# A change to a kernel

A Trainium2 kernel in raw Bass. Each change is traced through the code before it is run; then its result is given, and at the end why.

## The inputs

From the reference program:

~~~python
D_MODEL = 1024
BATCH = 1
SEQ = 256
DEPTH = 1
GRID_W = 64
CTX_LEN = 256
RMS_EPS = 1e-6
SHORT_CONV = 3
D_HYENA = 512
HYENA_ORDER = 2
HYENA_EMB_BANDS = 16
HYENA_EMB_DIM = 1 + 2 * HYENA_EMB_BANDS
HYENA_FILTER_HIDDEN = 64
HYENA_DECAY_TARGET = 1e-2
HYENA_MIN_DECAY = math.log(HYENA_DECAY_TARGET) / 1.5
HYENA_MAX_DECAY = math.log(HYENA_DECAY_TARGET) / 0.3
MLSTM_HEADS = 4
MLSTM_HEAD_DIM = 128
D_MLSTM = MLSTM_HEADS * MLSTM_HEAD_DIM
MLSTM_CHUNK = 128
N_BRANCHES = 2
HY_COLS = (HYENA_ORDER + 1) * D_HYENA
ML_COLS = 4 * D_MLSTM
GATE_COLS = 4 * MLSTM_HEADS
MERGE_COLS = N_BRANCHES * D_MODEL
ML_START = HY_COLS
GATE_START = ML_START + ML_COLS
MERGE_START = GATE_START + GATE_COLS
D_IN_PROJ = MERGE_START + MERGE_COLS
N_EXPERTS = 16
EC_CAPACITY_FACTOR = 2
D_FF_EXPERT = 2 * D_MODEL
DEPTH_2 = 2
HEAD_DIM = 64
ATTN_GROUPS = ((128, 1), (512, 4), (2048, 16))
N_GROUPS = len(ATTN_GROUPS)
HEADS_PER_GROUP = 6
N_ATTN_HEADS = N_GROUPS * HEADS_PER_GROUP
def setup_inputs(seed=0):
    out = dict(first_inputs(seed))
    for name, value in second_inputs(seed + 1).items():
        if name != "x":
            out[name + "_2"] = value
    return out
def setup_inputs(seed=0):
    import zlib
    import numpy as np
    out = dict(_drawn_inputs(seed))
    spreads = {}
    factors = {'b_ada': 3.164,
     'norm_mix_g': 8.0,
     'norm_ffn_g': 38.953,
     'hy_f_b1': 8.0,
     'hy_f_w2': 2.803,
     'hy_f_b2': 7.081,
     'hy_f_w3': 2.897,
     'ml_norm_g': 64.0,
     'rel_bias_2': 8.0,
     'b_in_2': 8.0,
     'ctx': 8.0,
     'c_ctx': 8.0,
     'b_in': 4.856,
     'ml_conv': 8.0,
     'w_branch_ml': 2.889,
     'final_norm_g': 2.704}
    for name, (base, spread) in spreads.items():
        noise = np.random.default_rng([zlib.crc32(name.encode()), seed]).standard_normal(out[name].shape)
        drawn = base * np.exp(spread * noise) if base else spread * noise
        out[name] = __import__('jax').numpy.asarray(drawn.astype(out[name].dtype))
    for name, factor in factors.items():
        out[name] = (out[name] * factor).astype(out[name].dtype)
    return out
~~~

## The kernel

This version passes the check below. Parts that the changes do not touch are left out, as marked.

~~~python
from contextlib import ExitStack
import numpy as np
import concourse.bass as bass
from concourse import mybir
F32 = mybir.dt.float32
F32R = mybir.dt.float32r
ACT = mybir.ActivationFunctionType
ALU = mybir.AluOpType
AX = mybir.AxisListType
P = 128
T = 256
D = 1024
KD = D // P
# ... lines 14 to 25 left out
EXPERTS, CAP, FF = 16, 32, 2048
NFFT = 511
EPS = 1e-6
BIG = 1e4
AH, AD, NG = 18, 64, 3
# ... lines 31 to 36 left out
ALPHA = (2 * DEPTH_2) ** 0.25
LN_EPS = 1e-5
NEG = -1e30
C_ADA, C_NMIX, C_NFFN, C_BIN, C_BMERGE = 0, 48, 56, 64, 92
D_HYC, D_MLC, D_MLG, D_C, D_CC, D_HSKIP = 0, 36, 60, 64, 72, 80
E_QKA, E_QKR, E_GG = 0, 18, 34
QKR_AT = (3, 3, 2, 0, 0, 0)
VR_AT = (0, 0, 0, 2, 1, 1)
AHEAD = 2
class Units:
    def __init__(self):
        self.first, self.engine, self.count, self.per = {}, [], [], {"A": 0, "V": 0}
    def add(self, name, n, engines="V"):
        self.first[name] = len(self.engine)
        for i in range(n):
            e = engines[i % len(engines)]
            self.per[e] += 1
            self.engine.append(e)
            self.count.append(self.per[e])
    def add_pairs(self, name, n):
        self.add(name, 2 * n, "V")
        for i in range(n):
            u = self.at(name, 2 * i)
            self.count[u], self.count[u + 1] = self.count[u + 1], self.count[u]
    def freed_before(self, u, v):
        for w in range(u + 1, v):
            if self.engine[w] == self.engine[u]:
                self.count[w] -= 1
        self.count[u] = self.count[v] - 1
    def at(self, name, i=0):
        return self.first[name] + i
def norm_units(units, name, turned, early):
    units.add(name, 3, "V")
    if turned:
        units.add(f"{turned}.0", 2, "V")
    units.add(f"{name}.last", 1, "V")
    units.freed_before(units.at(name, early), units.at(f"{name}.last"))
    if turned:
        units.add(f"{turned}.1", 2, "V")
def layer_units(units, l):
    if l == 0:
        units.add(f"xT{l}.0", 2, "V")
        units.add(f"xT{l}.1", 2, "V")
    units.add(f"va{l}", 6, "V")
# ... lines 81 to 194 left out
def kernel_program(nc, a, k, out):
    U = plan_units()
    with ExitStack() as ctx:
        def sb(name, cols, rows=P):
            return ctx.enter_context(nc.sbuf_tensor(name + "_sb", [rows, cols], F32))
        def sem(name):
            return ctx.enter_context(nc.semaphore(name))
        bank = [ctx.enter_context(nc.psum_tensor(f"bank{i}", [P, 512], F32)) for i in range(8)]
        arena_r = {}
        with ExitStack() as places:
            def part_tensor(name, cols):
                return places.enter_context(nc.sbuf_tensor(name + "_parts", [P, cols], F32R))
# ... lines 207 to 221 left out
        sm = sb("sm", 640)
# ... lines 223 to 237 left out
        x3 = x[:].rearrange("p (t d) -> p t d", t=2)
# ... lines 239 to 287 left out
        fnorm = region(16048, D)
        acc = region(21552, 2, D)
        sgs = region(23616, 2, P)
        sgT = region(23872, T)
# ... lines 292 to 295 left out
        ysb = region(26152, T)
# ... lines 297 to 306 left out
        va = region(4608, 2, AH * AD)
# ... lines 308 to 326 left out
        hTp = tuple(v.rearrange("p k t -> p (k t)").rearrange("p (k s t) -> p k s t", k=KD // 2, s=2)
# ... lines 328 to 470 left out
        halves, half_at, n_part = [], {}, 0
# ... lines 472 to 517 left out
        def halves_by(name, i=0):
            return sum(h[2] <= U.at(name, i) for h in halves)
# ... lines 520 to 526 left out
        def part(n, hi, t=ring_r):
# ... lines 528 to 537 left out
        def wait_emptied(eng, name, n=None):
            last = {}
# ... lines 540 to 550 left out
        def _(sp):
# ... lines 552 to 566 left out
            for n, (parts, last) in enumerate(slots):
                if n >= RING:
                    if n == S_OUT:
                        sp.wait_ge(s["unit_done"], U.at("bc5", 1) + 1)
                        for h in range(2):
                            sp.dma_start(part(N_PRE + h, 0, arena),
                                         by_k(a["w_out"][0])[:, 4 * h:4 * h + 4, 512:D]).then_inc(s["out_landed"], 16)
                    sp.wait_ge(s["unit_done"], slots[n - RING][1] + 1)
                load(n, parts)
                if n == S_ADA[0, 1]:
                    sp.dma_start(win.rearrange("p a b c -> p (a b c)"), k["win"]).then_inc(s["win_landed"], 16)
                    sp.dma_start(x3, a["x"][0].rearrange("(t p) d -> p t d", p=P)).then_inc(s["x_landed"], 16)
# ... lines 579 to 592 left out
            sp.wait_ge(s["unit_done"], U.at("out1.last") + 1)
            for j in (7, 8, 9):
                expert_load(0, j, place_of(j))
            wait_emptied(sp, "out1.last")
# ... lines 597 to 604 left out
            for j in range(11, 2 * PER_EXPERT):
                sp.wait_ge(s["slots_used"], (EXPERTS - 2) * PER_EXPERT + place_of(j) - XRING + 3)
                expert_load(EXPERTS - 2 + j // PER_EXPERT, j % PER_EXPERT, place_of(j))
            for n, (src, _, _, _) in enumerate(halves):
                if n < RING:
                    sp.wait_ge(s["slots_used"], EXPERTS * PER_EXPERT - XRING + len(first_place) + EXPERT_RING[n] + 1)
                elif halves[n - RING][3]:
                    sp.wait_ge(s["slots_used"], EXPERTS * PER_EXPERT + halves[n - RING][3])
# ... lines 613 to 615 left out
                for l in range(DEPTH_2):
                    i = n - half_at["va", l] - RING
                    if n == (RING - 1 if l == 0 else half_at["ff", 0] + RING + 3):
                        if l == 0:
                            sp.wait_ge(s["slots_used"], EXPERTS * PER_EXPERT)
# ... lines 621 to 633 left out
                    if n == half_at["mixo", l] + RING - 1:
                        for dst, w in ((ln1[:, 0], "ln1_g_2"), (ln1[:, 1], "ln1_b_2")):
                            sp.dma_start(dst, spread_row(a[w], l * D, D)).then_inc(s["ln1_landed"], 16)
                    if n == half_at["ff", l] + RING:
                        for dst, w in ((ln2[:, 0], "ln2_g_2"), (ln2[:, 1], "ln2_b_2")):
                            sp.dma_start(dst, spread_row(a[w], l * D, D)).then_inc(s["ln2_landed"], 16)
            for i in range(4):
                t, h = divmod(i, 2)
                sp.wait_ge(s["y_ready"], i + 1)
                sp.dma_start(out[0, t * P:(t + 1) * P, 512 * h:512 * h + 512],
                             x3[:, t, 512 * h:512 * h + 512]).then_inc(s["out_saved"], 16)
# ... lines 645 to 647 left out
        def _(pool):
# ... lines 649 to 680 left out
            for n in range(len(halves)):
                pool.wait_ge(s["hi_ready"], n + 1)
                low, high = half(n, ring_r)
                g.tensor_tensor(low, half(n)[0], high.bitcast(F32), ALU.subtract).then_inc(s["lo_ready"], 1)
        @block.scalar
        def _(act):
            A = nc.scalar
            chain = [0]
            def link(ins):
                chain[0] += 1
                ins.then_inc(s["act_step"], 1)
                act.wait_ge(s["act_step"], chain[0])
            def take(name, i=0):
                u = U.at(name, i)
                assert U.engine[u] == "A", name
                act.wait_ge(s["unit_done"], u + 1)
                return bank[u % 8]
            def give(ins):
                ins.then_inc(s["freed_act"], 1)
            def root(k, dst, src):
                act.wait_ge(s["var_ready"], k)
                A.activation(dst, src, ACT.Sqrt).then_inc(s["sqrt_ready"], 1)
# ... lines 703 to 842 left out
            for h in range(HEADS):
# ... lines 844 to 847 left out
                for t in range(2):
                    b = take(f"inter{h}.{t}")
                    if h:
                        act.wait_ge(s["freed_dve"], U.count[U.at(f"num{h - 1}.{t}")])
# ... lines 852 to 868 left out
            root(2, sm[:, 40:48], sm[:, 32:40])
# ... lines 870 to 886 left out
            root(3, sm[:, 8:10], sm[:, 4:6])
# ... lines 888 to 890 left out
            def expert(e, last=False):
                act.wait_ge(s["slots_used"], e * PER_EXPERT + 4)
                A.activation(sact, bank[0][:], ACT.Silu).then_inc(s["a_read"], 1)
                if last:
                    return
                act.wait_ge(s["slots_used"], e * PER_EXPERT + 12)
                A.copy(ysb, bank[0][:, 0:T]).then_inc(s["y_evac"], 1)
            with act.Fori(0, EXPERTS - 1) as e:
                expert(e)
            expert(EXPERTS - 1, True)
            high_made = [0]
            def high_parts(count):
                for n in range(high_made[0], min(count, len(halves))):
# ... lines 904 to 911 stand in the diff
                return take(name, i)
            def set_aside(name, i, c=None):
                high_parts(halves_by(name, 2 * i + 1) + AHEAD)
                for j in range(2):
                    u, n = U.at(name, 2 * i + j), folds[0]
                    folds[0] += 1
# ... lines 918 to 920 left out
                    A.activation(spare[:, n % 3], bank[u % 8][:, T:2 * T], ACT.Identity,
                                 bias=0.0 if c is None else colC[:, c + j:c + j + 1]).then_inc(s["spared"], 1)
            def take_folded(name, i=0, c=None):
# ... lines 924 to 926 left out
                act.wait_ge(s["folded"], folds[0])
                return bank[u % 8]
            def next_root(n):
                nroot[0] += 1
                root(nroot[0], sm[:, 8:8 + n], sm[:, 0:n])
            def high_x(name, t):
                for i in range(2):
                    u = U.at(f"{name}.{t}", i)
                    act.wait_ge(s["unit_done"], u + 1)
                    A.copy(hTp[i][:, :, 0, t * P:(t + 1) * P],
                           bank[u % 8][:].rearrange("p (k t) -> p k t", k=4)).then_inc(s["x_hi"], 1)
            def norm_root(t):
                nroot[0] += 1
# ... lines 940 to 955 stand in the diff
                    def softmax_exp():
                        act.wait_ge(s["sc_ready"], HPG * l + j + 1)
                        A.activation(sc[:, 0:3], sc[:, 0:3], ACT.Exp, bias=sm[:, 58:59], accum_out=sm[:, 60:61])
                        A.activation(sc[:, 3:9], sc[:, 3:9], ACT.Exp, bias=sm[:, 59:60],
                                     accum_out=sm[:, 61:62]).then_inc(s["exp_done"], 1)
# ... lines 961 to 974 left out
                for i in range(8):
                    b = take_folded(f"gr{l}.{i}", 0, l * P + E_GG + 2 * i)
                    if i >= 2:
                        act.wait_ge(s["freed_dve"], U.count[U.at(f"yrT{l}.{i - 2}")])
                    give(A.activation(gtmp[:, i % 2], b[:], ACT.Silu))
                high_parts(halves_by(f"mixA{l}", 3) + AHEAD)
# ... lines 981 to 987 stand in the diff
                for i in range(2, NF // 2):
                    b = take_folded(f"ffg{l}.{i}")
                    if i < 4:
                        act.wait_ge(s["freed_dve"], U.count[U.at(f"ffun{l}", i - 2)])
                    else:
                        act.wait_ge(s["freed_dve"], U.count[U.at(f"ffu{l}.{i - 2}")])
                    give(A.activation(gtmp[:, i % 2], b[:], ACT.Silu))
                    set_aside(f"ffu{l}.{i}", 0)
                high_parts(halves_by(f"down{l}.last") + AHEAD)
                norm_parts(f"xT{l + 1}" if l < DEPTH_2 - 1 else None)
        @block.vector
        def _(dve):
            V = nc.vector
            chain = [0]
            def link(ins):
                chain[0] += 1
                ins.then_inc(s["dve_step"], 1)
                dve.wait_ge(s["dve_step"], chain[0])
            def take(name, i=0):
                u = U.at(name, i)
                assert U.engine[u] == "V", name
                dve.wait_ge(s["unit_done"], u + 1)
                return bank[u % 8]
            def give(ins):
                ins.then_inc(s["freed_dve"], 1)
            def tt(o, i0, i1, op=ALU.mult):
                return V.tensor_tensor(o, i0, i1, op)
            def stt(o, i0, sc, i1, op0, op1):
                return V.scalar_tensor_tensor(o, i0, sc, i1, op0, op1)
            def inv_root(k, var, rt, inv):
                dve.wait_ge(s["sqrt_ready"], k)
                link(V.reciprocal(inv, rt))
            give(V.tensor_copy(colB[:, 0:80], take("pack_b")[:, 0:80]))
            dve.wait_ge(s["freed_dve"], U.count[U.at("pack_b")])
            dve.sem_inc(s["cols_ready"], 1)
            def sine_arg(b, col, dst, tmp):
# ... lines 1024 to 1026 left out
                link(V.tensor_scalar(tmp, dst, 1 / (2 * np.pi), magic, ALU.mult, ALU.add))
# ... lines 1028 to 1035 left out
            dve.sem_inc(s["freed_dve"], 1)
# ... lines 1037 to 1044 left out
            dve.sem_inc(s["freed_dve"], 1)
            bn = sm[:, 64:64 + 48].rearrange("p (t h c) -> p t h c", t=4, h=2)
# ... lines 1047 to 1084 left out
            dve.wait_ge(s["freed_dve"], U.count[U.at("reltab")])
            dve.sem_inc(s["rel_ready"], 1)
            ada_row(0, 3)
            def ada_columns(batch):
# ... lines 1089 to 1092 left out
                dve.wait_ge(s["freed_dve"], U.count[U.at(f"adacol{batch}", 3)])
# ... lines 1094 to 1124 left out
            tt(hx_pair[1], modulated, hx_pair[0].bitcast(F32), ALU.subtract).then_inc(s["x_split"], 1)
# ... lines 1126 to 1137 left out
            def conv(k, dst, wc, stride, rows, last_unit):
                dve.wait_ge(s["freed_act"], U.count[last_unit])
# ... lines 1140 to 1167 left out
            tt(hc_pair[1], modulated, hc_pair[0].bitcast(F32), ALU.subtract).then_inc(s["c_split"], 1)
            gate_weights = w_gate[:].rearrange("p (k c) -> p k c", k=KD)
            link(V.tensor_copy(wg_pair[0], gate_weights))
            tt(wg_pair[1], gate_weights, wg_pair[0].bitcast(F32), ALU.subtract).then_inc(s["wg_split"], 1)
# ... lines 1172 to 1184 left out
            dve.sem_inc(s["freed_dve"], 1)
# ... lines 1186 to 1194 left out
            dve.wait_ge(s["freed_dve"], U.count[U.at("crow", 1)])
# ... lines 1196 to 1203 left out
            dve.wait_ge(s["freed_dve"], U.count[U.at("xrow", 1)])
# ... lines 1205 to 1214 left out
            dve.sem_inc(s["freed_dve"], 1)
# ... lines 1216 to 1225 left out
            for first, sums in ((0, folded_z), (4, folded_x)):
# ... lines 1227 to 1229 left out
                tt(late, late, early, ALU.subtract).then_inc(s["z_folded"], 1)
# ... lines 1231 to 1241 left out
            dve.sem_inc(s["freed_dve"], 1)
            def w_distance(h):
# ... lines 1244 to 1257 left out
                dve.sem_inc(s["freed_dve"], 1)
            for h in range(HEADS):
# ... lines 1260 to 1266 left out
                for t in range(2):
                    b = take(f"num{h}.{t}")
                    dve.wait_ge(s["freed_act"], U.count[U.at(f"inter{h}.{t}")])
                    give(tt(NUM[:, t, h], b[:, 0:258].rearrange("p (d c) -> p d c", d=2), tmpB[:, t], ALU.add))
            def spectrum(o):
# ... lines 1272 to 1275 left out
                if o:
                    wait_emptied(dve, "hT")
                    link(V.tensor_copy(yb_pair[0], YB))
                    tt(yb_pair[1], YB, yb_pair[0].bitcast(F32), ALU.subtract).then_inc(s["yb_split"], 1)
                    dve.wait_ge(s["unit_done"], U.at("yo0", 1) + 1)
                for f in range(2):
# ... lines 1282 to 1289 left out
                    dve.wait_ge(s["freed_dve"], U.count[U.at(f"uf{o}", 2 * f + 1)])
                dve.sem_inc(s["y_spec"], 1)
            spectrum(0)
            dve.wait_ge(s["freed_dve"], U.count[U.at("num3.1")])
# ... lines 1294 to 1313 left out
            for i in range(2):
# ... lines 1315 to 1322 left out
                dve.wait_ge(s["freed_dve"], U.count[U.at("yo0", i)])
# ... lines 1324 to 1337 left out
            for i in range(2):
                b = take("yo1", i)[:].rearrange("p (c s t) -> p c s t", c=2, s=2)
                c = slice(2 * i, 2 * i + 2)
# ... lines 1341 to 1348 left out
                link(tt(b[:, :, 1], b[:, :, 1], terms[:, :, 1], ALU.subtract))
                V.tensor_copy(high[:, :, P:T], b[:, :, 0])
                link(V.tensor_copy(high[:, :, P - 1::-1], b[:, :, 1]))
                tt(low[:, :, P:T], b[:, :, 0], high[:, :, P:T].bitcast(F32), ALU.subtract)
                tt(low[:, :, P - 1::-1], b[:, :, 1], high[:, :, P - 1::-1].bitcast(F32), ALU.subtract).then_inc(s["z_split"], 1)
                dve.wait_ge(s["z_split"], i + 1)
                dve.sem_inc(s["freed_dve"], 1)
            for c in range(2, 4):
                gated_branch(c)
            for c in range(4):
# ... lines 1359 to 1363 left out
                tt(low, b, high.bitcast(F32), ALU.subtract).then_inc(s["merged_ready"], 1)
                dve.wait_ge(s["merged_ready"], c + 1)
                dve.sem_inc(s["freed_dve"], 1)
# ... lines 1367 to 1371 left out
            for i in range(4):
                n, t = divmod(i, 2)
                u = U.at("out1", i) if i < 3 else U.at("out1.last")
                b = take("out1", i) if i < 3 else take("out1.last")
                dve.wait_ge(s["freed_dve"], U.count[u] - 1)
                link(tt(mtmp[:, 2], b[:], bc2[:, 512 * n:512 * n + 512]))
                v = x3[:, t, 512 * n:512 * n + 512]
                give(tt(v, v, mtmp[:, 2], ALU.add))
# ... lines 1380 to 1395 stand in the diff
            link(ins)
            dve.sem_inc(s["freed_dve"], 1)
            link(V.tensor_reduce(sm[:, 24:26], affn, AX.X, ALU.max))
            link(tt(affn, affn, sm[:, 24:26].unsqueeze(2).broadcast_to([P, 2, 16]), ALU.subtract))
            dve.sem_inc(s["soft_arg"], 1)
            dve.wait_ge(s["aff_exp"], 1)
# ... lines 1402 to 1406 left out
            dve.wait_ge(s["freed_dve"], U.count[U.at("affT")])
            def select(e):
                tt(aff1, affT, ident[0:16, bass.ds(e, 1)].broadcast_to([16, T])).then_inc(s["row_masked"], 1)
                dve.wait_ge(s["row_spread"], e + 1)
                row = bank[3][:, T:2 * T]
                for t in range(2):
                    own = affn[:, t, bass.ds(e, 1)]
                    V.tensor_scalar(rjunk[0][:, t], row, own, 0.0, ALU.is_gt, ALU.add, accum_out=rank[:, 0, t:t + 1])
                    ins = V.scalar_tensor_tensor(rjunk[1][:, t], row, own, ltmask[:, t], ALU.is_equal, ALU.mult,
# ... lines 1416 to 1420 left out
                for t in range(2):
                    ins = V.tensor_scalar(sel[:, t], iota, rank[:, 0, t:t + 1], sm[:, 12 + t:13 + t], ALU.is_equal, ALU.mult)
                ins.then_inc(s["sel_ready"], 1)
            def gathered_tokens(e):
                dve.wait_ge(s["gathered"], e + 1)
                got = bank[1][:, 0:T].rearrange("p (d c) -> p d c", d=KD)
# ... lines 1427 to 1429 left out
            def gated_selection(e):
                dve.wait_ge(s["sel_ready"], e + 1)
                for t in range(2):
                    ins = V.tensor_scalar(sgs[:, t].rearrange("p (g c) -> p g c", g=4),
                                          iota.unsqueeze(1).broadcast_to([P, 4, CAP]),
                                          rank[:, 0, t:t + 1], affn[:, t, bass.ds(e, 1)], ALU.is_equal, ALU.mult)
# ... lines 1436 to 1440 left out
            V.memset(acc, 0.0).then_inc(s["acc_done"], 1)
            def expert(e, last=False):
                if not last:
# ... lines 1444 to 1446 left out
                tt(hact, bank[1][:], sact).then_inc(s["hact"], 1)
                dve.wait_ge(s["sg_turned"], e + 1)
                V.tensor_copy(sgT, bank[3][:, 0:T]).then_inc(s["sgT_evac"], 1)
                if not last:
                    gated_selection(e + 1)
                dve.wait_ge(s["hT_turned"], e + 1)
                V.tensor_copy(hTs.rearrange("p c t -> p (c t)"), bank[2][:]).then_inc(s["hT_evac"], 1)
                if not last:
                    gathered_tokens(e + 1)
                if last:
                    dve.wait_ge(s["acc_done"], EXPERTS)
                    wait_emptied(dve, "bc5")
                    for t in range(2):
                        link(tt(acc[:, t], acc[:, t], bc5))
                        link(tt(x3[:, t], x3[:, t], acc[:, t], ALU.add))
                    for g in range(4):
                        rows_ = slice(32 * g, 32 * g + 32)
                        ins = V.tensor_copy(gate_rows[rows_], bc5[rows_, g * T:(g + 1) * T])
                    link(ins)
                    dve.wait_ge(s["slots_used"], EXPERTS * PER_EXPERT)
                    tt(ysb, bank[0][:, 0:T], gate_rows).then_inc(s["y_evac"], 1)
                dve.wait_ge(s["scat_done"], e + 1)
                dve.wait_ge(s["acc_done"], e + 1)
                if last:
                    return
                for n in range(4):
                    o = acc[:, :, n * T:(n + 1) * T]
                    ins = tt(o, bank[4 + n][:].rearrange("p (t d) -> p t d", t=2), o, ALU.add)
                ins.then_inc(s["acc_done"], 1)
# ... lines 1476 to 1501 stand in the diff
                    c, t = order[i]
                    b = held[c, t] = take(name, i) if i < 3 else take(f"{name}.last")
                    link(stt(b[:], x3[:, t, 512 * c:512 * c + 512], ALPHA, b[:], ALU.mult, ALU.add))
                    return V.bn_stats(bn[:, t, c], b[:])
                def normed(t, ins):
                    nonlocal signalled
                    link(ins)
                    link(V.bn_aggr(sm[:, 24 + 2 * t:26 + 2 * t], bn[:, t].rearrange("p h c -> p (h c)")))
                    dve.sem_inc(s["var_ready"], 1)
                    nroot[0] += 1
                    if t == 0:
                        dve.wait_ge(landed_sem, landed_count)
                    for c in range(2):
                        b = held[c, t][:]
                        ins = stt(b, b, sm[:, 24 + 2 * t:25 + 2 * t], w[:, 0, 512 * c:512 * c + 512], ALU.subtract, ALU.mult)
                    link(ins)
                    inv_root(nroot[0], sm[:, 25 + 2 * t:26 + 2 * t], sm[:, 8 + t:9 + t], sm[:, 16 + t:17 + t])
                    for c in range(2):
                        ins = stt(x3[:, t, 512 * c:512 * c + 512], held[c, t][:], sm[:, 16 + t:17 + t],
                                  w[:, 1, 512 * c:512 * c + 512], ALU.mult, ALU.add)
# ... lines 1522 to 1524 left out
                        dve.sem_inc(s["freed_dve"], 1)
# ... lines 1526 to 1530 left out
                if early == 2:
                    summed(2)
                if turned:
                    low_x(turned, 0, n0)
                normed(1, summed(3))
                if turned:
# ... lines 1537 to 1548 stand in the diff
            def fold(name, i, outs=None):
                b = bank[U.at(name, 2 * i) % 8]
                for j in range(2):
                    n, v = folds[0], bank[U.at(name, 2 * i + j) % 8]
                    folds[0] += 1
                    dve.wait_ge(s["spared"], n + 1)
                    dst = outs[:, j] if outs is not None else b[:, j * T:(j + 1) * T]
                    tt(dst, v[:, 0:T], spare[:, n % 3], ALU.add).then_inc(s["folded"], 1)
                dve.wait_ge(s["folded"], folds[0])
                return b
            def fold_first(name, i):
                b = fold(name, i)
                dve.sem_inc(s["freed_dve"], 1)
# ... lines 1562 to 1569 stand in the diff
                    for t in range(2):
                        b = take(f"va{l}", 2 * i + t)
                        give(tt(va[:, t, 512 * i:512 * i + wd], b[:, 0:wd], vbias_a[:, 512 * i:512 * i + wd], ALU.add))
                for i in range(9):
                    fold(f"qka{l}", i, qka[:, 2 * i:2 * i + 2])
                    dve.sem_inc(s["freed_dve"], 2)
                def attention_out(j):
                    b = take(f"attn{l}.{j}")
                    for t in range(2):
                        ins = V.tensor_scalar(ya[:, t, j * AD:(j + 1) * AD], b[:, t * AD:(t + 1) * AD], sm[:, 62 + t:63 + t], None, ALU.mult)
                    give(ins)
                relg = relB.rearrange("p (g j) t -> p g j t", g=NG)
                for j in range(HPG):
# ... lines 1583 to 1585 left out
                    else:
                        dve.wait_ge(s["freed_dve"], U.count[U.at(f"va{l}", 5)])
# ... lines 1588 to 1590 left out
                    give(stt(sc[:, 0:3], b0[:, 0:384].rearrange("p (g t) -> p g t", g=3), scale, relg[:, :, j, P:T], ALU.mult, ALU.add))
                    give(stt(c1[:, 0:2], b1[:].rearrange("p (g t) -> p g t", g=2), scale, relg[:, 0:2, j], ALU.mult, ALU.add))
                    give(stt(c1[:, 2], b2[:, 0:T], scale, relg[:, 2, j], ALU.mult, ALU.add))
                    dve.wait_ge(s["freed_dve"], U.count[U.at(f"score{l}.{j}", 2)])
                    V.tensor_reduce(sm[:, 56:57], sc[:, 0:3], AX.XY, ALU.max)
                    link(V.tensor_reduce(sm[:, 57:58], sc[:, 3:9], AX.XY, ALU.max))
                    link(V.tensor_scalar(sm[:, 58:60], sm[:, 56:58], -1.0, None, ALU.mult))
# ... lines 1598 to 1618 left out
                    if j:
                        dve.wait_ge(s["freed_dve"], U.count[U.at(f"attn{l}.{j - 1}")])
# ... lines 1621 to 1632 left out
                for h in range(RH):
                    for t in range(2):
                        dve.wait_ge(s["freed_act"], U.count[U.at(f"ro{l}.{h}", t)])
# ... lines 1636 to 1643 left out
                for n in range(8):
                    fold(f"gate{l}", n)
                    dve.sem_inc(s["freed_dve"], 1)
# ... lines 1647 to 1653 left out
                for c in range(8):
                    fold(f"gr{l}.{c}", 0)
                    dve.sem_inc(s["freed_dve"], 1)
                    dve.wait_ge(s["freed_act"], U.count[U.at(f"gr{l}.{c}")])
# ... lines 1658 to 1660 left out
                    hi, lo = (ybTp[c // 4][:, 2 * (c % 4):2 * (c % 4) + 2, s_] for s_ in range(2))
# ... lines 1662 to 1675 left out
                if l == 0:
                    dve.wait_ge(s["x_done"], 4)
                layer_norm(f"mixo{l}", ((0, 0), (0, 1), (1, 0), (1, 1)), ln1, s["ln1_landed"], 32 * (l + 1),
                           s["x_done"], 8 * l + 4, f"x2T{l}", 8 * l + 4)
                for t in range(2):
                    b = take(f"ffun{l}", t)
                    dve.wait_ge(s["freed_act"], U.count[U.at(f"ffgn{l}", t)])
                    give(tt(hn[:, t], b[:], gtmp[:, t]))
                for i in range(2, NF // 2):
                    fold(f"ffg{l}.{i}", 0)
                    dve.sem_inc(s["freed_dve"], 1)
# ... lines 1687 to 1690 left out
                    dve.wait_ge(s["freed_act"], U.count[U.at(f"ffg{l}.{i}")])
# ... lines 1692 to 1698 left out
        def _(pe):
            M = nc.tensor
            def open_unit(name, i=0):
                u = U.at(name, i)
                if u >= 8:
                    v = u - 8
                    pe.wait_ge(freed[U.engine[v]], U.count[v])
# ... lines 1706 to 1708 left out
            def mm(o, l, r, first=True, last=True):
                return M.matmul(o, l, r, start=first, stop=last)
            def tr(o, i):
                return M.transpose(o, i, ident[:])
            def gemm_T(name, i, w, cols, xT, nk=KD, turned=None):
                b = open_unit(name, i)
                for j, c in enumerate(cols):
                    for q in range(nk):
                        if turned and i + j == 0 and q % 2 == 0:
                            wait_emptied(pe, turned, q // 2 + 1)
# ... lines 1719 to 1735 left out
            def split_N(name, i, n0, pair, t, made=None, between=None):
                b = open_unit(name, i)
                c = slice(t * P, (t + 1) * P)
                for q in range(KD):
                    if q == 4 and between is not None:
                        between()
                    if q % 4 == 0:
                        pe.wait_ge(s["pre_hi"], split_slots.index(n0 + q // 4) + 1)
# ... lines 1744 to 1748 left out
                for q in range(KD):
                    if q % 4 == 0:
                        pe.wait_ge(s["pre_lo"], split_slots.index(n0 + q // 4) + 1)
                    ins = mm(b[:], pair[0][:, q, c], part(n0 + q // 4, 0)[:, q % 4], False, q == KD - 1)
                close(ins)
            def turn(name, src3, n=4, ready=None, count=0):
                for i in range(n):
                    if ready and i % 2 == 0:
                        pe.wait_ge(ready, count + i // 2 + 1)
# ... lines 1758 to 2000 left out
            def turn_out(t):
                wait_emptied(pe, "out1" if t == 0 else "out1.last", 3 if t == 0 else 1)
# ... lines 2003 to 2035 left out
            def spread_gates(e):
                pe.wait_ge(s["row_masked"], e + 1)
                mm(bank[3][:, T:2 * T], ones[0:16], aff1).then_inc(s["row_spread"], 1)
# ... lines 2039 to 2046 left out
            def expert(e, pair, second, last=False):
# ... lines 2048 to 2061 left out
                for c in range(8):
                    w = slot_of(c, 2)
                    o = bank[c // 4]
# ... lines 2065 to 2069 left out
                    if c == 3 and not last:
                        spread_gates(e + 1)
                pe.wait_ge(s["sg_copied"], e + 1)
                if not last:
                    pe.wait_ge(s["sel_ready"], e + 2)
                for t in range(2):
                    ins = tr(bank[3][:, t * P:(t + 1) * P], sgs[:, t])
                ins.then_inc(s["sg_turned"], 1)
                pe.wait_ge(s["hact"], e + 1)
                for c in range(4):
                    ins = tr(bank[2][:, c * P:(c + 1) * P], hact[:, c:512:4])
                ins.then_inc(s["hT_turned"], 1)
                if not last:
                    gather(e + 1)
                pe.wait_ge(s["hT_evac"], e + 1)
                for r in range(4):
                    w = slot_of(8 + r, 4)
                    for c in range(4):
                        for g in range(4):
                            ins = mm(bank[0][32 * g:32 * g + 32, 0:T], hTs[:, c, 32 * r:32 * r + 32], w[c][:, T * g:T * (g + 1)],
                                     r + c == 0, r + c == 6)
                    ins.then_inc(s["slots_used"], 1)
# ... lines 2092 to 2101 stand in the diff
            expert(1, None, 1)
            with pe.Fori(2, EXPERTS - 2, 2) as e:
                expert(e, e, 0)
                expert(e + 1, e, 1)
            expert(EXPERTS - 2, EXPERTS - 2, 0)
            expert(EXPERTS - 1, EXPERTS - 2, 1, True)
# ... lines 2108 to 2111 left out
            def mm3(o, lhs, rhs, first, last):
                mm(o, lhs[0], rhs[0], first, False)
                mm(o, lhs[0], rhs[1], False, False)
                return mm(o, lhs[1], rhs[0], False, last)
            def both(pair, *at):
                return tuple(v[at] for v in pair)
            def tokens(q, t):
                v = hTp[q // 4][:, q % 4, :, t * P:(t + 1) * P]
# ... lines 2120 to 2130 left out
            def unit_wide(name, i, n):
                for j in range(2):
                    wide_T(name, 2 * i + j, n, j * P, hTp, KD)
            def cols_T(o, n, c, xT, nk):
                w = weights(n)
                for q in range(nk):
                    ins = mm3(o, both(w, slice(None), q, slice(c, c + P)), both(xT, slice(None), q), q == 0, q == nk - 1)
                return ins
            def unit_T(name, i, n, xT, nk=KD, c0=0):
                b = open_unit(name, i)
                for j in range(2):
                    ins = cols_T(b[:, j * T:(j + 1) * T], n, c0 + j * P, xT, nk)
                close(ins)
            def turn_x(name, t, count):
                for i in range(2):
                    pe.wait_ge(s["x_done"], count + 2 * t + i + 1)
                    b = open_unit(f"{name}.{t}", i)
                    for j in range(4):
# ... lines 2149 to 2159 stand in the diff
                            w = weights(n + q // 4)
                        ins = mm3(b[:], tokens(q, t), both(w, slice(None), q % 4), q == 0, q == KD - 1)
                        if t == 1 and q == 3:
                            ins.then_inc(s["slots_used"], 1)
                    close(ins)
            def chunk_N(name, i0, n, width, xT, made=None):
# ... lines 2166 to 2168 left out
                for h in range(steps):
# ... lines 2170 to 2172 left out
                    for t in range(2):
                        for q in range(nk):
                            kt_ = h * nk + q
                            x_ = tokens(kt_, t) if xT is hTp else both(xT, slice(None), kt_, slice(t * P, (t + 1) * P))
                            ins = mm3(banks[t][:, 0:width], x_,
                                      both(w, slice(None), q, slice(0, width)), kt_ == 0, kt_ == KD - 1)
                        if h == steps - 1:
                            close(ins)
                    if h < steps - 1:
                        ins.then_inc(s["slots_used"], 1)
# ... lines 2183 to 2190 stand in the diff
                    unit_wide(f"qka{l}", i, half_at["qka", l] + i)
                wait_emptied(pe, f"qka{l}")
                def attention(j):
                    wait_emptied(pe, f"pT{l}.{j}")
                    if j == 0:
                        wait_emptied(pe, f"va{l}")
                    b = open_unit(f"attn{l}.{j}")
                    for t in range(2):
                        terms = [(g, kt_) for g in range(NG) for kt_ in range(t + 1)]
                        for n, (g, kt_) in enumerate(terms):
                            c = (HPG * g + j) * AD
                            blk = g if t == 0 else 3 + 2 * g + kt_
                            ins = mm(b[:, t * AD:(t + 1) * AD], pT[:, blk], va[:, kt_, c:c + AD], n == 0, n == len(terms) - 1)
                    close(ins)
                for j in range(HPG):
# ... lines 2206 to 2223 left out
                    for i in range(QKR_AT[j]):
                        unit_wide(f"qkr{l}.{j}", i, half_at["qkr", l, j] + i)
                    for i in range(VR_AT[j]):
                        chunk_N(f"vr{l}.{j}", 2 * i, half_at["vr", l, j] + 2 * i, 512, hTp)
# ... lines 2228 to 2328 left out
def constants():
# ... lines 2330 to 2343 left out
    tt = np.linspace(0.0, 1.0, T, dtype=f)[:, None]
# ... lines 2345 to 2347 left out
    lo, hi = np.log(1e-2) / 1.5, np.log(1e-2) / 0.3
# ... lines 2349 to 2423 left out
~~~

## The check

Each version is built for the chip and then run in the instruction-level simulator with its race detector on. The run must end, and the outputs must be finite and agree with the reference within bounds. A version can fail by a data race, a semaphore race, a deadlock, NaN or inf, wrong values, a read of memory that it has not written, or a refusal by the build. The simulator fills memory that was never written with NaN and refuses most reads of bytes that still belong to an earlier tile.

## Change 1, to the kernel above

~~~diff
--- before.py
+++ after.py
@@ -904,8 +904,9 @@
                     act.wait_ge(half_landed[n % RING], 16 * (n // RING + 1))
                     A.copy(half(n, ring_r)[1], half(n)[0]).then_inc(s["hi_ready"], 1)
                 high_made[0] = max(high_made[0], count)
-            root(4, sm[:, 8:10], sm[:, 4:6])
-            nroot = [4]
+            high_parts(1)
+            root(4, sm[:, 8:9], sm[:, 4:5])
+            nroot = [5]
             folds = [0]
             def take2(name, i=0):
                 high_parts(halves_by(name, i) + AHEAD)
@@ -940,16 +941,19 @@
                 act.wait_ge(s["var_ready"], nroot[0])
                 A.activation(sm[:, 8 + t:9 + t], sm[:, 25 + 2 * t:26 + 2 * t], ACT.Sqrt,
                              bias=cst[:, 2:3]).then_inc(s["sqrt_ready"], 1)
-            def norm_parts(name):
+            def norm_parts(name, count=0):
                 for t in range(2):
                     norm_root(t)
+                    if t == 1:
+                        high_parts(count)
                     if name:
                         high_x(name, t)
             high_parts(AHEAD)
             for l in range(DEPTH_2):
                 if l == 0:
-                    for t in range(2):
-                        high_x(f"xT{l}", t)
+                    high_x("xT0", 0)
+                    root(5, sm[:, 9:10], sm[:, 5:6])
+                    high_x("xT0", 1)
                 for i in range(9):
                     set_aside(f"qka{l}", i, l * P + E_QKA + 2 * i)
                 for j in range(HPG):
@@ -981,7 +985,7 @@
                 for i in range(4):
                     set_aside(f"mixB{l}", i)
                 high_parts(halves_by(f"mixo{l}.last") + AHEAD)
-                norm_parts(f"x2T{l}")
+                norm_parts(f"x2T{l}", halves_by(f"mixo{l}.last") + AHEAD + 1)
                 for t in range(2):
                     b = take2(f"ffgn{l}", t)
                     give(A.activation(gtmp[:, t], b[:], ACT.Silu))
@@ -1380,16 +1384,17 @@
                 dve.wait_ge(s["freed_dve"], U.count[u])
                 ins = V.bn_stats(bn[:, t, n], v)
             link(ins)
-            def rms(kroot, stats):
-                for t in range(2):
-                    link(V.bn_aggr(sm[:, 16 + 2 * t:18 + 2 * t], stats[:, t].rearrange("p h c -> p (h c)")))
-                m2 = sm[:, 16:20].rearrange("p (t c) -> p t c", c=2)
-                link(tt(sm[:, 4:6], m2[:, :, 0], m2[:, :, 0]))
-                link(tt(sm[:, 4:6], sm[:, 4:6], m2[:, :, 1], ALU.add))
-                link(V.tensor_scalar(sm[:, 4:6], sm[:, 4:6], EPS, None, ALU.add))
+            def mean_squares(tiles):
+                for t in tiles:
+                    link(V.bn_aggr(sm[:, 16 + 2 * t:18 + 2 * t], bn[:, t].rearrange("p h c -> p (h c)")))
+                m2 = sm[:, 16:20].rearrange("p (t c) -> p t c", c=2)[:, tiles[0]:tiles[-1] + 1]
+                v = sm[:, 4 + tiles[0]:5 + tiles[-1]]
+                link(tt(v, m2[:, :, 0], m2[:, :, 0]))
+                link(tt(v, v, m2[:, :, 1], ALU.add))
+                link(V.tensor_scalar(v, v, EPS, None, ALU.add))
                 dve.sem_inc(s["var_ready"], 1)
-                inv_root(kroot, sm[:, 4:6], sm[:, 8:10], sm[:, 12:14])
-            rms(3, bn)
+            mean_squares((0, 1))
+            inv_root(3, sm[:, 4:6], sm[:, 8:10], sm[:, 12:14])
             b = take("route")
             for t in range(2):
                 ins = stt(affn[:, t], b[:, t * 16:(t + 1) * 16], sm[:, 12 + t:13 + t], shift_row, ALU.mult, ALU.add)
@@ -1476,26 +1481,38 @@
             with dve.Fori(0, EXPERTS - 1) as e:
                 expert(e)
             expert(EXPERTS - 1, True)
-            result = [bank[4 + n][:].rearrange("p (t d) -> p t d", t=2) for n in range(4)]
-            quarter = [slice(n * T, (n + 1) * T) for n in range(4)]
-            quarter_bn = sm[:, 64:64 + 48].rearrange("p (t h c) -> p t h c", t=2, h=4)
-            for n in range(4):
-                ins = tt(result[n], result[n], x3[:, :, quarter[n]], ALU.add)
-            link(ins)
-            for t in range(2):
-                for n in range(4):
-                    ins = V.bn_stats(quarter_bn[:, t, n], result[n][:, t])
-            link(ins)
-            rms(4, quarter_bn)
-            for t in range(2):
-                for n in range(4):
-                    ins = stt(x3[:, t, quarter[n]], result[n][:, t], sm[:, 12 + t:13 + t], fnorm[:, quarter[n]], ALU.mult, ALU.mult)
-                    if n % 2:
-                        ins.then_inc(s["x_done"], 1)
+            def low_x(name, t, n0):
+                for i in range(2):
+                    b = take(f"{name}.{t}", i)[:].rearrange("p (k t) -> p k t", k=4)
+                    dve.wait_ge(s["x_hi"], n0 + i + 1)
+                    hi, lo = (hTp[i][:, :, s_, t * P:(t + 1) * P] for s_ in range(2))
+                    give(tt(lo, b, hi.bitcast(F32), ALU.subtract))
+            result = [[bank[4 + 2 * t + c][:] for c in range(2)] for t in range(2)]
+            columns_of = (slice(0, 512), slice(512, D))
+            def summed_tile(t):
+                for c in range(2):
+                    ins = tt(result[t][c], result[t][c], x3[:, t, columns_of[c]], ALU.add)
+                link(ins)
+            def normed_tile(t):
+                for c in range(2):
+                    ins = V.bn_stats(bn[:, t, c], result[t][c])
+                link(ins)
+                mean_squares((t,))
+            def scaled_tile(t):
+                inv_root(4 + t, sm[:, 4 + t:5 + t], sm[:, 8 + t:9 + t], sm[:, 12 + t:13 + t])
+                for c in range(2):
+                    stt(x3[:, t, columns_of[c]], result[t][c], sm[:, 12 + t:13 + t], fnorm[:, columns_of[c]],
+                        ALU.mult, ALU.mult).then_inc(s["x_done"], 1)
+            summed_tile(0)
+            normed_tile(0)
+            scaled_tile(0)
+            dve.sem_inc(s["freed_dve"], 2)
+            summed_tile(1)
+            low_x("xT0", 0, 0)
+            normed_tile(1)
+            scaled_tile(1)
             dve.wait_ge(s["x_done"], 4)
-            dve.sem_inc(s["acc_done"], 1)
-            dve.sem_inc(s["freed_dve"], 2)
-            nroot, folds = [4], [0]
+            nroot, folds = [5], [0]
             def layer_norm(name, order, w, landed_sem, landed_count, signal, signalled, turned=None, n0=0):
                 held = {}
                 def summed(i):
@@ -1537,12 +1554,6 @@
                     low_x(turned, 1, n0 + 2)
             def flat(v, i):
                 return v[:, 2 * i:2 * i + 2].rearrange("p k t -> p (k t)")
-            def low_x(name, t, n0):
-                for i in range(2):
-                    b = take(f"{name}.{t}", i)[:].rearrange("p (k t) -> p k t", k=4)
-                    dve.wait_ge(s["x_hi"], n0 + i + 1)
-                    hi, lo = (hTp[i][:, :, s_, t * P:(t + 1) * P] for s_ in range(2))
-                    give(tt(lo, b, hi.bitcast(F32), ALU.subtract))
             def split(pair, i, b):
                 link(V.tensor_copy(flat(pair[0], i), b[:]))
                 give(tt(flat(pair[1], i), b[:], flat(pair[0], i).bitcast(F32), ALU.subtract))
@@ -1562,8 +1573,7 @@
                 return b
             for l in range(DEPTH_2):
                 if l == 0:
-                    for t in range(2):
-                        low_x(f"xT{l}", t, 2 * t)
+                    low_x("xT0", 1, 2)
                 dve.wait_ge(s["vb_landed"], 16 * (l + 1))
                 for i in range(3):
                     wd = 512 if i < 2 else 128
@@ -2092,10 +2102,12 @@
                 pe.wait_ge(s["y_evac"], e + 1)
                 pe.wait_ge(s["sgT_evac"], e + 1)
                 pe.wait_ge(s["acc_done"], e + 1)
-                for t in range(2):
+                for n in range(2):
                     for g in range(4):
-                        ins = mm(bank[4 + g][:, t * T:(t + 1) * T], sgT[32 * g:32 * g + 32, t * P:(t + 1) * P], ysb[32 * g:32 * g + 32])
-                        if last and (t, g) in ((0, 3), (1, 2)):
+                        t = (g + n) % 2 if last else n
+                        o = bank[4 + 2 * t + g // 2][:, (g % 2) * T:(g % 2 + 1) * T] if last else bank[4 + g][:, t * T:(t + 1) * T]
+                        ins = mm(o, sgT[32 * g:32 * g + 32, t * P:(t + 1) * P], ysb[32 * g:32 * g + 32])
+                        if last and (n, g) in ((0, 3), (1, 2)):
                             ins.then_inc(s["unit_done"], 1)
                 ins.then_inc(s["scat_done"], 1)
             expert(0, None, 0)
@@ -2149,11 +2161,11 @@
                         d = 4 * i + j
                         ins = tr(b[:, j * P:(j + 1) * P], x3[:, t, d * P:(d + 1) * P])
                     close(ins)
-            def first_chunk_N(name, n, turned, count):
+            def first_chunk_N(name, n, turned, count, turn_at=5):
                 for t in range(2):
                     b = open_unit(name, t)
                     for q in range(KD):
-                        if t == 0 and q == 5:
+                        if t == 0 and q == turn_at:
                             turn_x(turned, 1, count)
                         if q % 4 == 0:
                             wait_emptied(pe, f"{turned}.{t}", q // 4 + 1)
@@ -2183,8 +2195,7 @@
             for l in range(DEPTH_2):
                 if l == 0:
                     turn_x(f"xT{l}", 0, 0)
-                    pe.wait_ge(s["acc_done"], EXPERTS + 1)
-                first_chunk_N(f"va{l}", half_at["va", l], f"xT{l}", 8 * l)
+                first_chunk_N(f"va{l}", half_at["va", l], f"xT{l}", 8 * l, 5 if l else 7)
                 for i in range(1, 3):
                     chunk_N(f"va{l}", 2 * i, half_at["va", l] + 2 * i, 512 if i < 2 else 128, hTp)
                 for i in range(9):
~~~

### Trace

1. The diff, hunk by hunk.
- ACT, root(4): `high_parts(1)` is added; the root covers `sm[:, 8:9]` from `sm[:, 4:5]`; `nroot = [5]`.
- ACT, `norm_parts`: an optional `high_parts(count)` at t=1; `root(5, sm[:, 9:10], sm[:, 5:6])` goes between the two `high_x` calls.
- ACT, x2T: the count is `halves_by(mixo.last) + AHEAD + 1`.
- DVE: `rms` becomes `mean_squares(tiles)` with `inv_root` outside.
- DVE, after the experts: per-tile norm over banks 4..7; `low_x("xT0", 0, 0)` comes early; `sem_inc(freed_dve, 2)` is earlier; the `acc_done` increment is gone; `nroot` is 5.
- DVE: `low_x` moves up, and l=0 keeps only tile 1.
- PE: the last expert's scatter gets new banks and a new order.
- PE: `turn_at` is added, 7 for l=0; the wait `acc_done >= EXPERTS + 1` is removed.

2. Root counts. `mean_squares((0, 1))` gives var_ready 3, read by `root(3, ...)`. Tile 0 gives 4 and tile 1 gives 5. ACT runs root(4) then root(5), so sqrt_ready is 4 then 5, and DVE asks `inv_root(4 + t, ...)`. The next norm uses 6 on both sides because both `nroot` lists start at 5. The counts agree.

3. Shapes. For tiles (1,), m2 is `[:, 1:2]`, so `m2[:, :, 0]` is [P,1] and v is `sm[:, 5:6]`. For (0,1), v is `sm[:, 4:6]`. `bn[:, t, c]` holds six columns from 512 values, as `layer_norm` already does, and aggregation takes twelve columns. The DVE chain is linked at each read after write. `stt` on `result[t][c]` has one PSUM input and x3 or fnorm in SBUF, which the Trainium skill's PSUM page allows (at most one tensor input from PSUM).

4. Scatter addresses. With last, n=0: g=0 has t=0, bank 4; g=1 has t=1, bank 6, columns 256..511; g=2 has t=0, bank 5; g=3 has t=1, bank 7. With n=1: g=0 goes to bank 6, columns 0..255; g=1 to bank 4, columns 256..511; g=2 to bank 7; g=3 to bank 5. Each half bank is written once. Quarter g lands in c = g//2, offset (g%2)·256, which matches `columns_of`. Each matmul starts its own group and none accumulates, so clearing bits loses no data. `unit_done` still rises twice, and scat_done is on the eighth matmul. Values are right.

5. Do different row tiles meet in one bank? Before, row tile g always wrote bank 4+g. Now bank 6 gets g=1 at position 1 and g=0 at position 4; bank 4 gets positions 0 and 5; bank 7 positions 3 and 6; bank 5 positions 2 and 7. The skill's PSUM page warns that different row tiles cannot access one bank at the same time. The nearest pair is three issues apart, and the tensor page's row tiles start a few nanoseconds apart, so on silicon the position 4 matmul could start while position 1 drains. The same page says matmuls start and finish in program order, which orders the data but not the overlap. Whether the check models this overlap is not settled by the printed lines. The rotation `(g + n) % 2` separates neighbours. This stays an open risk.

6. Does the removed `acc_done` wait leave a bank unprotected? Two units, call them d and d+1, are closed by the scatter, followed in order by xT0.0 (d+2, d+3), xT0.1 (d+4, d+5) and va0 (d+6 on), if nothing lies between. `plan_units` is left out, so d mod 8 is not printed. In the passing code xT0.0's two units were written after x_done 1 and x_done 2, while all of banks 4..7 were still being read for tile 1; so xT0.0 lies in banks 0..3. With d mod 8 = 6, xT0.0 is 0,1, xT0.1 is 2,3, va0.0 and va0.1 are 4,5, and the next two are 6,7.

7. In that layout, va0.0 opens after `turn_x` has waited x_done 1 and 2, both raised by the `stt`s that last read banks 4 and 5. Banks 6 and 7 open only after `turn_x(xT0, 1)` has waited x_done 3 and 4, on the same PE queue. With d mod 8 = 7, va0.0 is bank 5 and va0.1 bank 6, also covered. With d mod 8 = 0, va0.0 would be bank 6, opened before tile 1 is read. Nothing printed excludes this last case, though the choice of tile 0 in banks 4 and 5 fits the first.

8. Does the early `sem_inc(s["freed_dve"], 2)` free banks too soon? It fires before `summed_tile(1)`. It must precede low_x's gives, since units are counted in order: 2, then two for xT0.0, then two for xT0.1. The consumers of d and d+1 come after PE's x_done 4 wait, so the reads are ordered by x_done instead. Earlier freed_dve increments were waited for at affT.

9. Deadlock around tile 0. ACT root(4) needs var_ready 4 from `normed_tile(0)`. DVE scales and raises x_done 1, 2. PE turns xT0.0. ACT `high_x("xT0", 0)` raises x_hi 1, 2. DVE, after `summed_tile(1)`, does `low_x`, then var_ready 5, and ACT root(5) follows. DVE raises x_done 3, 4 and PE turns xT0.1. PE needs halves 0 and 1 for q 0..6, their high parts made by `high_parts(1)` and `high_parts(AHEAD)` before `high_x`. No cycle.

10. Turn position 7. Inside the q loop at t=0, `turn_x` closes xT0.1 before va0.0 closes, as at 5, so unit_done order is unchanged. `wait_emptied` at q=4 asks for the second xT0.0 give, which low_x has made.

11. ACT and DVE on one bank. `low_x` waits `x_hi >= n0 + i + 1` before reading the bank that ACT copied, so xT0.0 is read in turn. Low parts go to s=1, beside the s=0 halves ACT already wrote at that stage.

12. `high_parts(1)` before root(4). It waits half_landed[0], issued once `slots_used` reaches the bound with `EXPERT_RING[0]`, which depends on PE's last expert, not on root(4), so it does not deadlock. Could the high half's bytes still be an expert weight that PE reads? Formerly var_ready 4 put this copy after scat_done. The addresses of `half` and `EXPERT_RING` are left out; the load's wait covers at least its own bytes. Limiting the call to half 0 fits a place freed early, but it is not shown.

13. `high_parts` in `norm_parts`. With H = halves_by(mixo.last), it makes halves up to H+2. Loading H+2 needs half H+2−RING used. With RING of 3 or more that is at most H−1, finished by mixo.last. RING is left out. The copy comes after norm_root(1), so DVE's `inv_root` for tile 1 is not held on it. Later calls with smaller counts do nothing, because of `max`.

14. Weighing. No printed line gives a certain failure. Counts, shapes, values and queue order close. The riskiest new access is PE's write into banks 4..7 without the acc_done wait, closed by `pe.wait_ge(s["x_done"], count + 2 * t + i + 1)` under the likely bank layout. Behind it are the row tiles sharing banks and the earlier copy of half 0, either of which would appear as a data race. The forecast is a pass, with a race as the main alternative.

Verdict before the run: it passes the check (chance of passing: 70 in 100).

### Result

The version failed with a data race.

~~~text
PsumBankConflict: PSUM bank conflict (core 0): PE WRITE(bank6) and the earlier PE WRITE(bank6) both use PSUM bank 6, partitions 0-31, and nothing orders them: the earlier instruction is PE instruction #4347 and engine PE is only synchronized with PE instructions through #4345. PSUM collision: two Tensor Engine matmuls from different row tiles (stationary operands at SBUF partitions 32 and 0, tiling mode 32x128) write the same PSUM bank quadrant (partitions 0-127 and 0-127) without ordering. The PE array runs different row tiles of one tiling mode concurrently; on trn2 this is NRT error 1004 (PSUM_COLLISION) at 4 or more fp32 columns per matmul and silently wrong sums at 1-2 columns.
Prior Instruction I-9023 :  PE Matmult out=[dt.float32@bank6_set+256:[[512, 128], [1, 256]]] in=[dt.float32@arena_sb_set+979752:[[29800, 32], [1, 256]], dt.float32@arena_sb_set+977600:[[29800, 32], [1, 128]]] start_tensor_calc=True stop_tensor_calc=True tile_size=(32, 128) tile_position=(32, 0) 
Current Instruction I-9026 :  PE Matmult out=[dt.float32@bank6_set:[[512, 128], [1, 256]]] in=[dt.float32@arena_sb_set+26152:[[29800, 32], [1, 256]], dt.float32@arena_sb_set+24000:[[29800, 32], [1, 128]]] start_tensor_calc=True stop_tensor_calc=True tile_size=(32, 128) tile_position=(0, 0) 
~~~

## Trying a fix

Step 5 found this pair: #4347 (I-9023, row tile 32, bank 6 +256) and I-9026 (row tile 0, bank 6 +0), with PE synchronized only through #4345. Banks 4, 5 and 7 repeat it. Between n=0 and n=1 the last scatter needs PE to wait for completion.

~~~diff
--- before.py
+++ after.py
@@ -2108,6 +2108,9 @@
                         o = bank[4 + 2 * t + g // 2][:, (g % 2) * T:(g % 2 + 1) * T] if last else bank[4 + g][:, t * T:(t + 1) * T]
                         ins = mm(o, sgT[32 * g:32 * g + 32, t * P:(t + 1) * P], ysb[32 * g:32 * g + 32])
-                        if last and (n, g) in ((0, 3), (1, 2)):
+                        if last and (n, g) in ((0, 2), (1, 2)):
                             ins.then_inc(s["unit_done"], 1)
+                    if last and n == 0:
+                        ins.then_inc(s["sg_turned"], 1)
+                        pe.wait_ge(s["sg_turned"], e + 2)
                 ins.then_inc(s["scat_done"], 1)
             expert(0, None, 0)
~~~

The n=0 matmuls use four different banks, and so do the n=1 ones, so one wait separates every shared pair. `sg_turned` stands at 16 after sixteen experts; the fourth matmul makes it 17, which is e + 2. DVE's last wait, for 16, counts earlier PE increments. `unit_done` still rises twice. A left-out use of `sg_turned`, the early half 0 copy, or the removed `acc_done` wait could still fail the run. Chance of passing: 72 in 100.

The patched version passed the check.

The run confirms that one wait on `sg_turned` between the two rounds orders all four shared banks for the check; the patched version was not run on a chip. It cures the fault and keeps the layout of one tile per pair of banks. It gives up any overlap between the rounds. The first `unit_done` increment also moved one matmul earlier; the run did not test that move alone.

## Why change 1 failed

The deciding rule is in the message and on the Trainium skill's PSUM page: different row tiles may not access one bank at the same time, and software must order them. Disjoint columns and queue order do not help. Before the change `bank[4 + g]` served both values of t, so one row tile owned each bank. A chip is exposed too: the page measured error 1004 at four or more columns, here 256, if the two overlap.

The trace in hindsight. Step 5 found the exact banks and pairs, then stopped: "Whether the check models this overlap is not settled by the printed lines. The rotation `(g + n) % 2` separates neighbours." Distance in issue order was taken as some protection, although the cited page says that software must synchronize different row tiles and the check promises a race detector. The absence of a `pe.wait_ge` inside the loop, against `bank[4 + g]` before, decided it. Step 14 is the false step: it says "No printed line gives a certain failure", while the diff prints both outputs and both row tiles with no wait between them, and it ranks this below the `acc_done` wait.

The other suspicions of step 14 also stand in the patched version: it leaves `high_parts(1)` alone and does not restore the `acc_done` wait before `first_chunk_N`. It passed the check with both. It keeps the layout of banks 4 to 7 that steps 6 and 7 reason about, though the number of the first unit remains among the left-out lines.

To carry over. When a change remaps the PSUM outputs of matmuls whose stationary slices start at different 32-partition rows, list the row tile beside each bank; two row tiles of one tiling mode in one bank and quadrant can collide unless the later matmul waits for the earlier one to complete, whatever their columns or issue order.
